# Pacing of the adaLN weight loads around the look-ahead weight tiles and the norm crossing

A Trainium2 kernel in Tile, reviewed for correctness before it was run.

## The reference

~~~python
import jax, jax.numpy as jnp
from jax import lax
import numpy as np
D_MODEL = 2048
BATCH = 1
SEQ = 256
DEPTH = 2
N_MIXERS = 2
N_HEADS = 16
HEAD_DIM = D_MODEL // N_HEADS
ROT_DIM = HEAD_DIM // 4
ROPE_THETA = 500000.0
EPS = 1e-6
A_KV_HEADS = 4
IDX_HEADS = 16
IDX_DIM = 64
IDX_ROT_DIM = IDX_DIM // 4
IDX_TOPK_MAX = 256
A_QBLOCK = 128
A_IN = N_HEADS * HEAD_DIM + 2 * A_KV_HEADS * HEAD_DIM + IDX_HEADS * IDX_DIM + IDX_DIM + IDX_HEADS
MOBA_BLOCK = 256
MOBA_TOPK = 3
B_QBLOCK = 32
B_IN = 3 * N_HEADS * HEAD_DIM
D_FF = -(-8 * D_MODEL // (3 * 256)) * 256
N_A = (DEPTH + 1) // 2
N_B = DEPTH // 2
kernel_name = "hybrid_dsa_moba_sandwich_adaln"
def rms_norm(x, g):
    xf = x.astype(jnp.float32)
    y = xf * lax.rsqrt(jnp.mean(xf * xf, axis=-1, keepdims=True) + EPS)
    return (y * g.astype(jnp.float32)).astype(x.dtype)
def partial_rope(x, positions, rot_dim):
    half = rot_dim // 2
    inv_freq = ROPE_THETA ** (-jnp.arange(half, dtype=jnp.float32) / half)
    ang = positions.astype(jnp.float32)[:, :, None] * inv_freq
    cos = jnp.cos(ang)[:, :, None, :]
    sin = jnp.sin(ang)[:, :, None, :]
    xf = x.astype(jnp.float32)
    x1 = xf[..., :half]
    x2 = xf[..., half:rot_dim]
    out = jnp.concatenate([x1 * cos - x2 * sin, x2 * cos + x1 * sin, xf[..., rot_dim:]], axis=-1)
    return out.astype(x.dtype)
def dsa_mixer(h, positions, w_in, w_o):
    B, S, _ = h.shape
    sizes = [N_HEADS * HEAD_DIM, A_KV_HEADS * HEAD_DIM, A_KV_HEADS * HEAD_DIM,
             IDX_HEADS * IDX_DIM, IDX_DIM]
    cuts = [int(v) for v in np.cumsum(sizes)]
    q, k, v, qi, ki, wi = jnp.split(h @ w_in, cuts, axis=-1)
    q = partial_rope(q.reshape(B, S, N_HEADS, HEAD_DIM), positions, ROT_DIM)
    k = partial_rope(k.reshape(B, S, A_KV_HEADS, HEAD_DIM), positions, ROT_DIM)
    v = v.reshape(B, S, A_KV_HEADS, HEAD_DIM)
    qi = partial_rope(qi.reshape(B, S, IDX_HEADS, IDX_DIM), positions, IDX_ROT_DIM)
    ki = partial_rope(ki.reshape(B, S, 1, IDX_DIM), positions, IDX_ROT_DIM)[:, :, 0]
    wi = wi.astype(jnp.float32) * (IDX_HEADS ** -0.5 * IDX_DIM ** -0.5)
    n_sel = min(IDX_TOPK_MAX, S // 4)
    rep = N_HEADS // A_KV_HEADS
    scale = HEAD_DIM ** -0.5
    key_pos = jnp.arange(S)
    def block(i):
        start = i * A_QBLOCK
        qpos = start + jnp.arange(A_QBLOCK)
        qb = lax.dynamic_slice_in_dim(q, start, A_QBLOCK, axis=1)
        qib = lax.dynamic_slice_in_dim(qi, start, A_QBLOCK, axis=1)
        wib = lax.dynamic_slice_in_dim(wi, start, A_QBLOCK, axis=1)
        dots = jnp.einsum('bqhd,bsd->bqhs', qib, ki, preferred_element_type=jnp.float32)
        isc = jnp.einsum('bqhs,bqh->bqs', jax.nn.relu(dots), wib)
        causal = key_pos[None, :] <= qpos[:, None]
        isc = jnp.where(causal[None], isc, -jnp.inf)
        _, sel = lax.top_k(isc, n_sel)
        valid = sel <= qpos[None, :, None]
        kg = jax.vmap(lambda kb, ib: kb[ib])(k, sel)
        vg = jax.vmap(lambda vb, ib: vb[ib])(v, sel)
        qg = qb.reshape(B, A_QBLOCK, A_KV_HEADS, rep, HEAD_DIM)
        logits = jnp.einsum('bqgrd,bqkgd->bqgrk', qg, kg, preferred_element_type=jnp.float32) * scale
        logits = jnp.where(valid[:, :, None, None, :], logits, -jnp.inf)
        p = jax.nn.softmax(logits, axis=-1)
        o = jnp.einsum('bqgrk,bqkgd->bqgrd', p.astype(vg.dtype), vg)
        return o.reshape(B, A_QBLOCK, N_HEADS * HEAD_DIM)
    out = lax.map(block, jnp.arange(S // A_QBLOCK))
    out = jnp.transpose(out, (1, 0, 2, 3)).reshape(B, S, N_HEADS * HEAD_DIM)
    return out @ w_o
def moba_mixer(h, positions, w_in, w_o):
    B, S, _ = h.shape
    q, k, v = jnp.split(h @ w_in, 3, axis=-1)
    q = partial_rope(q.reshape(B, S, N_HEADS, HEAD_DIM), positions, ROT_DIM)
    k = partial_rope(k.reshape(B, S, N_HEADS, HEAD_DIM), positions, ROT_DIM)
    v = v.reshape(B, S, N_HEADS, HEAD_DIM)
    nb = -(-S // MOBA_BLOCK)
    pad = nb * MOBA_BLOCK - S
    kp = jnp.pad(k, ((0, 0), (0, pad), (0, 0), (0, 0)))
    vp = jnp.pad(v, ((0, 0), (0, pad), (0, 0), (0, 0)))
    kblk = kp.reshape(B, nb, MOBA_BLOCK, N_HEADS, HEAD_DIM)
    vblk = vp.reshape(B, nb, MOBA_BLOCK, N_HEADS, HEAD_DIM)
    kmean = jnp.mean(kblk.astype(jnp.float32), axis=2)
    k_bh = jnp.transpose(kblk, (0, 3, 1, 2, 4))
    v_bh = jnp.transpose(vblk, (0, 3, 1, 2, 4))
    n_sel = min(MOBA_TOPK, nb)
    scale = HEAD_DIM ** -0.5
    blk_ids = jnp.arange(nb)
    bi = jnp.arange(B)[:, None, None, None]
    hi = jnp.arange(N_HEADS)[None, None, :, None]
    def block(i):
        start = i * B_QBLOCK
        qpos = start + jnp.arange(B_QBLOCK)
        j = start // MOBA_BLOCK
        qb = lax.dynamic_slice_in_dim(q, start, B_QBLOCK, axis=1)
        gate = jnp.einsum('bqhd,bnhd->bqhn', qb.astype(jnp.float32), kmean)
        gate = jnp.where((blk_ids < j)[None, None, None, :], gate, -jnp.inf)
        _, sel = lax.top_k(gate, n_sel)
        sel_valid = sel < j
        kg = k_bh[bi, hi, sel]
        vg = v_bh[bi, hi, sel]
        past = jnp.einsum('bqhd,bqhnkd->bqhnk', qb, kg, preferred_element_type=jnp.float32) * scale
        past = jnp.where(sel_valid[..., None], past, -jnp.inf).reshape(B, B_QBLOCK, N_HEADS, n_sel * MOBA_BLOCK)
        own_k = lax.dynamic_slice_in_dim(kp, j * MOBA_BLOCK, MOBA_BLOCK, axis=1)
        own_v = lax.dynamic_slice_in_dim(vp, j * MOBA_BLOCK, MOBA_BLOCK, axis=1)
        own = jnp.einsum('bqhd,bkhd->bqhk', qb, own_k, preferred_element_type=jnp.float32) * scale
        own_pos = j * MOBA_BLOCK + jnp.arange(MOBA_BLOCK)
        own = jnp.where((own_pos[None, :] <= qpos[:, None])[None, :, None, :], own, -jnp.inf)
        p = jax.nn.softmax(jnp.concatenate([past, own], axis=-1), axis=-1)
        p_past = p[..., :n_sel * MOBA_BLOCK].reshape(B, B_QBLOCK, N_HEADS, n_sel, MOBA_BLOCK).astype(vg.dtype)
        p_own = p[..., n_sel * MOBA_BLOCK:].astype(own_v.dtype)
        o = (jnp.einsum('bqhnk,bqhnkd->bqhd', p_past, vg)
             + jnp.einsum('bqhk,bkhd->bqhd', p_own, own_v))
        return o.reshape(B, B_QBLOCK, N_HEADS * HEAD_DIM)
    out = lax.map(block, jnp.arange(S // B_QBLOCK))
    out = jnp.transpose(out, (1, 0, 2, 3)).reshape(B, S, N_HEADS * HEAD_DIM)
    return out @ w_o
def swiglu(h, w_in, w_out):
    u, g = jnp.split(h @ w_in, 2, axis=-1)
    return (jax.nn.silu(g) * u) @ w_out
def setup_inputs(seed: int = 0) -> dict:
    key = jax.random.key(seed)
    ks = jax.random.split(key, 13)
    f32 = jnp.float32
    hd = N_HEADS * HEAD_DIM
    x = jax.random.normal(ks[0], (BATCH, SEQ, D_MODEL), f32)
    c = jax.random.normal(ks[1], (BATCH, D_MODEL), f32)
    start = jax.random.randint(ks[2], (BATCH, 1), 0, 4096, dtype=jnp.int32)
    positions = start + jnp.arange(SEQ, dtype=jnp.int32)[None, :]
    a_w_in = jax.random.normal(ks[3], (N_A, D_MODEL, A_IN), f32) * D_MODEL ** -0.5
    a_w_o = jax.random.normal(ks[4], (N_A, hd, D_MODEL), f32) * hd ** -0.5
    b_w_in = jax.random.normal(ks[5], (N_B, D_MODEL, B_IN), f32) * D_MODEL ** -0.5
    b_w_o = jax.random.normal(ks[6], (N_B, hd, D_MODEL), f32) * hd ** -0.5
    ada_w = jax.random.normal(ks[7], (DEPTH, D_MODEL, 6 * D_MODEL), f32) * (0.5 * D_MODEL ** -0.5)
    ada_b = jax.random.normal(ks[8], (DEPTH, 6 * D_MODEL), f32) * 0.01
    norm_g = 1.0 + 0.02 * jax.random.normal(ks[9], (DEPTH, 4, D_MODEL), f32)
    ffn_w_in = jax.random.normal(ks[10], (DEPTH, D_MODEL, 2 * D_FF), f32) * D_MODEL ** -0.5
    ffn_w_out = jax.random.normal(ks[11], (DEPTH, D_FF, D_MODEL), f32) * D_FF ** -0.5
    return {"x": x, "c": c, "positions": positions,
            "a_w_in": a_w_in, "a_w_o": a_w_o, "b_w_in": b_w_in, "b_w_o": b_w_o,
            "ada_w": ada_w, "ada_b": ada_b, "norm_g": norm_g,
            "ffn_w_in": ffn_w_in, "ffn_w_out": ffn_w_out}
def reference(x, c, positions, a_w_in, a_w_o, b_w_in, b_w_o, ada_w, ada_b, norm_g, ffn_w_in, ffn_w_out):
    c_act = jax.nn.silu(c)
    for i in range(DEPTH):
        mod = (c_act @ ada_w[i] + ada_b[i])[:, None, :]
        sh1, sc1, g1, sh2, sc2, g2 = jnp.split(mod, 6, axis=-1)
        h = rms_norm(x, norm_g[i, 0]) * (1 + sc1) + sh1
        if i % N_MIXERS == 0:
            y = dsa_mixer(h, positions, a_w_in[i // 2], a_w_o[i // 2])
        else:
            y = moba_mixer(h, positions, b_w_in[i // 2], b_w_o[i // 2])
        x = x + g1 * rms_norm(y, norm_g[i, 1])
        h = rms_norm(x, norm_g[i, 2]) * (1 + sc2) + sh2
        y = swiglu(h, ffn_w_in[i], ffn_w_out[i])
        x = x + g2 * rms_norm(y, norm_g[i, 3])
    return x
_drawn_inputs = setup_inputs
def setup_inputs(seed=0):
    import zlib
    import numpy as np
    out = dict(_drawn_inputs(seed))
    spreads = {}
    factors = {}
    for name, (base, spread) in spreads.items():
        noise = np.random.default_rng([zlib.crc32(name.encode()), seed]).standard_normal(out[name].shape)
        drawn = base * np.exp(spread * noise) if base else spread * noise
        out[name] = __import__('jax').numpy.asarray(drawn.astype(out[name].dtype))
    for name, factor in factors.items():
        out[name] = (out[name] * factor).astype(out[name].dtype)
    return out
~~~

## The kernel before

This version deadlocked:

~~~text
DeadlockException: Deadlock detected!
Tile ada_3866 (needed by I-3867, InstDMACopy from kernel.py::126) is waiting for a slot of tag 'ada' (without tag= or offset=, a tile's tag is its name) of pool 'wp' (bufs=2); all of that tag's slots are held by ada_3820, ada_3825.
Tile raw_4309 (needed by I-4310, InstDMACopy from kernel.py::206) is waiting for a slot of tag 'raw' (without tag= or offset=, a tile's tag is its name) of pool 'wp' (bufs=5); all of that tag's slots are held by raw_4191, raw_4197, raw_4250, raw_4256, raw_4303.
If the tiles on a line above must be live at the same time, raise bufs= for their tag or give some of them another tag.
  line 833, in kernel: with tile.TileContext(nc) as tc, ExitStack() as ctx:
~~~

~~~python
from contextlib import ExitStack
from functools import cached_property
import numpy as np
import concourse.bass as bass
import concourse.tile as tile
from concourse import mybir
F32 = mybir.dt.float32
F32R = mybir.dt.float32r
I32 = mybir.dt.int32
AF = mybir.ActivationFunctionType
ALU = mybir.AluOpType
AX = mybir.AxisListType
D = 2048
S = 256
P = 128
KT = D // P
DEPTH = 2
N_HEADS = 16
HD = 128
ROT = 32
KV = 4
IH = 16
ID = 64
IROT = 16
TOPK = 64
DFF = 5632
FT = DFF // P
CUTS = (0, 8, 15, 22)
EPS = 1e-6
APART = 4
WARM = 10
THETA = 500000.0
QSCALE = float(HD ** -0.5)
ISCALE = float(IH ** -0.5 * ID ** -0.5)
NEG = -3.0e38
RS = 9.0 / 64.0
GONE = -3.4e38
TWO_PI_HI = 6.28125
TWO_PI_MID = float(np.float32(2 * np.pi - 6.28125).view(np.uint32).__and__(np.uint32(0xFFFFE000)).view(np.float32))
TWO_PI_LO = float(np.float32(2 * np.pi - 6.28125 - TWO_PI_MID))
INV_2PI = float(np.float32(1.0 / (2 * np.pi)))
ROUND_MAGIC = 12582912.0
PI_SAFE = 3.1415925
def trunk(ctx, tc, xT, xn, c, c_cols, pos, consts, mod_b, gains, ada, ada_rows, a_small, a_in, a_o, b_in, b_o, f_in, f_out, out):
    nc = tc.nc
    V, A, T, G = nc.vector, nc.scalar, nc.tensor, nc.gpsimd
    one = ctx.enter_context(tc.tile_pool(name="one", bufs=1))
    blk = ctx.enter_context(tc.tile_pool(name="blk", bufs=20))
    wp = ctx.enter_context(tc.tile_pool(name="wp", bufs=4))
    tmp = ctx.enter_context(tc.tile_pool(name="tmp", bufs=4))
    sm = ctx.enter_context(tc.tile_pool(name="sm", bufs=3))
    psum = ctx.enter_context(tc.tile_pool(name="psum", bufs=5, space=bass.MemoryType.PSUM))
    dram = ctx.enter_context(tc.tile_pool(name="dram", bufs=1, space=bass.MemoryType.DRAM))
    psum_a = ctx.enter_context(tc.tile_pool(name="psum_a", bufs=3, space=bass.MemoryType.PSUM))
    def big(dt=F32, shape=(P, 2, 512)):
        return blk.tile(list(shape), dt, tag="blk", name="blk")
    def t2(shape=(P, 2, 256), dt=F32):
        return tmp.tile(list(shape), dt, tag="t2", name="t2")
    def t1(w=S):
        return tmp.tile([P, w], F32, tag="t1", bufs=8, name="t1")
    def soft(shape):
        return tmp.tile(shape, F32, tag="soft", bufs=3, name="soft")
    def bank():
        return psum_a.tile([P, 512], F32, tag="bank", name="bank")
    def acc():
        return psum.tile([P, 512], F32, tag="acc", name="acc")
    c_b = one.tile([P, D], F32, name="c_b")
    c_row = wp.tile([P, D], F32, tag="ada", bufs=2, name="ada")
    nc.sync.dma_start(c_row[0:1, :], c)
    ones_m = one.tile([P, P], F32, name="ones_m")
    V.memset(ones_m, 1.0 / D)
    x_tile = one.tile([P, KT * S], F32, name="x")
    x = x_tile.rearrange("p (k s) -> p k s", k=KT)
    x_tok = x_tile.rearrange("p (t d) -> p t d", t=2)
    for j in range(0, KT, 4):
        nc.sync.dma_start(x[:, j:j + 4, :], xT[:, j:j + 4, :])
    for i in range(4):
        cb = acc()
        T.matmul(cb, ones_m[0:1, :], c_row[0:1, 512 * i:512 * i + 512], start=True, stop=True)
        A.activation(c_b[:, 512 * i:512 * i + 512], cb, AF.Silu, scale=float(D))
    modraw = one.tile([P, DEPTH * 6 * KT], F32, name="modraw")
    modlate = one.tile([P, 2 * KT], F32, name="modlate")
    def small_inputs():
        modb = one.tile([P, DEPTH * 6 * KT], F32, name="modb")
        nc.sync.dma_start(modb, mod_b)
        gain = one.tile([P, DEPTH * 4 * KT], F32, name="gain")
        nc.sync.dma_start(gain, gains)
        cst = one.tile([P, 4], F32, name="cst")
        nc.sync.dma_start(cst, consts)
        c_col = one.tile([P, KT], F32, name="c_col")
        nc.sync.dma_start(c_col, c_cols)
        A.activation(c_col, c_col, AF.Silu)
        return modb, gain, cst, c_col
    jp = t2((P, P))
    G.iota(jp, pattern=[[1, P]], base=0, channel_multiplier=-1, allow_small_or_imprecise_dtypes=True)
    ident = one.tile([P, P], F32, name="ident")
    V.tensor_scalar(ident, jp, 0.0, None, op0=ALU.is_equal)
    scaled_ident = one.tile([P, P], F32, name="scaled_ident")
    V.tensor_scalar(scaled_ident, ident, RS, None, op0=ALU.mult)
    tri1 = one.tile([P, S], F32, name="tri1")
    V.memset(tri1[:, :P], 0.0)
    tri = tri1[:, P:]
    V.tensor_scalar(tri, jp, 0.0, NEG, op0=ALU.is_gt, op1=ALU.mult)
    def rope_tables(col, cos_t, sin_t):
        posi = tmp.tile([P, S], I32, tag="t2", name="posi")
        nc.sync.dma_start(posi, pos.to_broadcast([P, S]))
        ang = t2((P, S))
        V.tensor_copy(ang, posi)
        V.tensor_scalar(ang, ang, cst[:, col:col + 1], None, op0=ALU.mult)
        n = t2((P, S))
        V.tensor_scalar(n, ang, INV_2PI, ROUND_MAGIC, op0=ALU.mult, op1=ALU.add)
        V.tensor_scalar(n, n, ROUND_MAGIC, None, op0=ALU.subtract)
        for part in (TWO_PI_HI, TWO_PI_MID, TWO_PI_LO):
            V.scalar_tensor_tensor(ang, n, -part, ang, op0=ALU.mult, op1=ALU.add)
        V.tensor_scalar(ang, ang, PI_SAFE, -PI_SAFE, op0=ALU.min, op1=ALU.max)
        A.activation(sin_t, ang, AF.Sin)
        A.activation(n, ang, AF.Sin, scale=0.5)
        V.tensor_mul(n, n, n)
        V.tensor_scalar(cos_t, n, -2.0, 1.0, op0=ALU.mult, op1=ALU.add)
        V.tensor_scalar(sin_t, sin_t, cst[:, col + 1:col + 2], None, op0=ALU.mult)
    def mod_col(layer, part, j):
        i = (layer * 6 + part) * KT + j
        return slice(i, i + 1)
    def ada_tile(layer, part, j):
        w = wp.tile([P, D], F32, tag="ada", bufs=2, name="ada")
        nc.sync.dma_start(w, ada[layer, part * KT + j])
        V.scalar_tensor_tensor(w, w, 1.0, c_b, op0=ALU.mult, op1=ALU.mult,
                               accum_out=modraw[:, mod_col(layer, part, j)])
    def ada_halves(part, j):
        for i, sums in enumerate((modraw, modlate)):
            w = big(F32, (P, D // 2))
            nc.sync.dma_start(w, ada[0, part * KT + j, :, i * (D // 2):(i + 1) * (D // 2)])
            V.scalar_tensor_tensor(w, w, 1.0, c_b[:, i * (D // 2):(i + 1) * (D // 2)], op0=ALU.mult, op1=ALU.mult,
                                   accum_out=sums[:, mod_col(0, part, j)])
    row_bank = []
    def ada_row_tile(layer, part, k):
        w = wp.tile([P, D], F32, tag="ada", bufs=2, name="ada")
        nc.sync.dma_start(w, ada_rows[k])
        if k == 0:
            row_bank.append(acc())
        b = row_bank[-1]
        for q in range(4):
            T.matmul(b[32 * q:32 * q + 32, :], c_col[:, k:k + 1].to_broadcast([P, 32]), w[:, 512 * q:512 * q + 512],
                     start=k == 0, stop=k == KT - 1, tile_position=(0, 32 * q))
        if k < KT - 1:
            return
        rows = t2((P, 512))
        A.activation(rows, b, AF.Copy)
        tb = bank()
        for i in range(4):
            T.transpose(tb[:, i * P:(i + 1) * P], rows[:, i * P:(i + 1) * P], ident)
        i = (layer * 6 + part) * KT
        V.tensor_copy(modraw[:, i:i + KT].rearrange("p (q i) -> p q i", q=4),
                      tb.rearrange("p (i q z) -> p q i z", i=4, q=4)[:, :, :, 0])
    class Pace:
        queue = []
        rate = 0.0
        due = 0.0
        ahead = False
    def ada_steps(n):
        for _ in range(min(n, len(Pace.queue))):
            fn, *args = Pace.queue.pop(0)
            fn(*args)
    def pace(parts, rate):
        assert not Pace.queue, len(Pace.queue)
        Pace.queue = [(ada_tile, layer_, p, j) for layer_, p in parts for j in range(KT)]
        Pace.rate, Pace.due = rate, 0.0
    def tick(dma):
        Pace.due += Pace.rate
        while Pace.due >= 1.0 and Pace.queue:
            Pace.due -= 1.0
            with tc.issue_after(dma.ins):
                ada_steps(1)
    def cols(t, layer, part, per):
        i = (layer * per + part) * KT
        return t[:, i:i + KT]
    def scale_cols(layer, part, norm):
        out = sm.tile([P, KT], F32, tag="cols", name="cols", bufs=8)
        V.tensor_add(out, cols(modraw, layer, part, 6), cols(modb, layer, part, 6))
        V.scalar_tensor_tensor(out, out, 1.0, cols(gain, layer, norm, 4), op0=ALU.add, op1=ALU.mult)
        return out
    def shift_cols(layer, part):
        out = sm.tile([P, KT], F32, tag="cols", name="cols", bufs=8)
        V.tensor_add(out, cols(modraw, layer, part, 6), cols(modb, layer, part, 6))
        return out
    def gate_cols(layer, part, norm):
        out = sm.tile([P, KT], F32, tag="cols", name="cols", bufs=8)
        V.tensor_add(out, cols(modraw, layer, part, 6), cols(modb, layer, part, 6))
        V.tensor_mul(out, out, cols(gain, layer, norm, 4))
        return out
    def row_of(col):
        b = bank()
        T.transpose(b[:KT, :P], col, ident)
        sb = sm.tile([KT, P], F32, tag="row", name="row", bufs=1)
        A.activation(sb, b[:KT, :P], AF.Copy, scale=RS)
        d = dram.tile([1, D], F32, tag="row", name="row_d", bufs=2)
        nc.sync.dma_start(d.rearrange("o (k p) -> (o k) p", p=P), sb)
        halves = [big(F32, (P, D // 2)) for _ in range(2)]
        for i, half in enumerate(halves):
            nc.sync.dma_start(half, d[:, i * (D // 2):(i + 1) * (D // 2)].to_broadcast([P, D // 2]))
        return [halves[g // 2][:, 512 * (g % 2):512 * (g % 2) + 512] for g in range(4)]
    def split(dst_hi, dst_lo, src):
        return A.activation(dst_hi, src, AF.Copy), V.tensor_sub(dst_lo, src, dst_hi)
    def load_split(src, kk, width, own=None, after=None):
        raw = wp.tile([P, kk, width], F32, tag="raw", bufs=5, name="raw")
        dma = nc.sync.dma_start(raw, src)
        if own == "blk":
            hi, lo = (big(F32R, (P, kk, width)) for _ in range(2))
        elif own == "ada":
            both = wp.tile([P, 2, kk, width], F32R, tag="ada", bufs=2, name="ada")
            hi, lo = both[:, 0], both[:, 1]
        else:
            hi = wp.tile([P, kk, width], F32R, tag="hi", bufs=4, name="hi")
            lo = wp.tile([P, kk, width], F32R, tag="lo", bufs=4, name="lo")
        if after:
            with tc.issue_after(after[0].ins):
                A.activation(hi, raw, AF.Copy)
            with tc.issue_after(after[1].ins):
                V.tensor_sub(lo, raw, hi)
        elif Pace.ahead:
            with tc.high_priority(offset=100):
                split(hi, lo, raw)
        else:
            split(hi, lo, raw)
        if not own and not after:
            tick(dma)
        return hi, lo
    class Group:
        def __init__(self, srcs, kk, widths, hs, half=False, new=acc, lone=False):
            self.srcs, self.kk, self.widths, self.hs, self.half = srcs, kk, widths, hs, half
            self.lone = lone
            if half and lone:
                self.acc = [new()[:, :S] for _ in widths]
            elif half:
                self.banks = [new() for _ in widths[::2]]
                self.acc = [self.banks[i // 2][:w, (i % 2) * S:(i % 2 + 1) * S] for i, w in enumerate(widths)]
            else:
                self.acc = [new() for _ in widths]
            self.nk = kk * len(srcs)
        def part(self, i, fs, hi, lo):
            def each():
                for f in fs:
                    o = sum(self.widths[:f])
                    for r in range(self.kk):
                        k = i * self.kk + r
                        yield f, self.acc[f], self.widths[f], k, self.hs(k), hi[:, r, o:o + self.widths[f]], lo[:, r, o:o + self.widths[f]]
            def wide(ends):
                for f, a, w, k, h, w_hi, _ in each():
                    if (k == self.nk - 1) == ends:
                        T.matmul(a[:w, :], w_hi, h, start=k == 0, stop=k == self.nk - 1)
            if self.half:
                for f, a, w, k, h, w_hi, w_lo in each():
                    first = k == 0 and (self.lone or f % 2 == 0)
                    T.matmul(a, w_hi, h[:, :S], start=first, stop=False, skip_group_check=True)
                    T.matmul(a, w_hi, h[:, S:], start=False, stop=False, skip_group_check=True)
                for f, a, w, k, h, w_hi, w_lo in each():
                    T.matmul(a, w_lo, h[:, :S], start=False, stop=k == self.nk - 1, skip_group_check=True)
                return
            wide(False)
            for f, a, w, k, h, _, w_lo in each():
                T.matmul(a[:w, S:], w_lo, h[:, :S], start=False, stop=False)
            wide(True)
        def load(self, i, own=None, after=None):
            return load_split(self.srcs[i], self.kk, sum(self.widths), own, after)
        def step(self, i, halves=None):
            hi, lo = halves or self.load(i)
            self.part(i, range(len(self.widths)), hi, lo)
        def run(self, apart=1):
            n = len(self.srcs) - apart
            for i in range(n):
                self.step(i)
            last = [load_split(self.srcs[i], self.kk, sum(self.widths)) for i in range(n, n + apart)]
            for f in range(len(self.widths)):
                for i, (hi, lo) in enumerate(last):
                    self.part(n + i, [f], hi, lo)
            return self
    def evac(dst, g, f, scale=1.0):
        a, w = g.acc[f], g.widths[f]
        if g.half:
            A.activation(dst, a, AF.Copy, scale=scale)
            return
        r = t1()
        A.activation(r[:w], a[:w, S:], AF.Copy, scale=scale)
        if scale == 1.0:
            V.tensor_add(dst, a[:w, :S], r[:w])
        else:
            V.scalar_tensor_tensor(dst, a[:w, :S], scale, r[:w], op0=ALU.mult, op1=ALU.add)
    class TokenGroup:
        def __init__(self, srcs, kk, hs, new=(acc, acc)):
            self.srcs, self.kk, self.hs, self.new = srcs, kk, hs, new
            self.nk = kk * len(srcs)
        @cached_property
        def accs(self):
            return [f() for f in self.new]
        def load(self, i, own=None, after=None):
            return load_split(self.srcs[i], self.kk, 512, own, after)
        def part(self, i, ts, hi, lo):
            for t in ts:
                for r in range(self.kk):
                    k = i * self.kk + r
                    h = self.hs(k)
                    for c in (0, S):
                        T.matmul(self.accs[t], h[:, c + t * P:c + (t + 1) * P], hi[:, r, :],
                                 start=k == 0 and c == 0, stop=False)
            for t in ts:
                for r in range(self.kk):
                    k = i * self.kk + r
                    T.matmul(self.accs[t], self.hs(k)[:, t * P:(t + 1) * P], lo[:, r, :],
                             start=False, stop=k == self.nk - 1)
        def step(self, i, halves=None):
            hi, lo = halves or self.load(i)
            self.part(i, range(2), hi, lo)
        def run(self, apart=0, waiting=()):
            n = len(self.srcs) - apart
            for i in range(n):
                self.step(i)
                while i == 1 and waiting:
                    waiting.pop(0)()
            self.left = [(i, *self.load(i)) for i in range(n, len(self.srcs))]
            return self
        def close(self, t):
            for i, hi, lo in self.left:
                self.part(i, [t], hi, lo)
        def warm(self, other, n):
            i, hi, _ = self.left[-1]
            for r in range(n):
                T.matmul(other.accs[0], self.hs(i * self.kk)[:, :P], hi[:, 0, :], start=True, stop=True)
        def out(self):
            v = big()
            for t in range(2):
                A.activation(v[:, t, :], self.accs[t], AF.Copy)
            return v
    def rsqrt_cols(v, n=2):
        y = sm.tile([P, n], F32, tag="ny", name="ny", bufs=5)
        z = sm.tile([P, n], F32, tag="nu", name="nu")
        m = sm.tile([P, n], F32, tag="nm", name="nm")
        V.tensor_scalar(y.bitcast(I32), v.bitcast(I32), -0.5, 1597463007.0, op0=ALU.mult, op1=ALU.add)
        V.tensor_scalar(m, v, RS, None, op0=ALU.mult)
        for w in (v, m):
            for t in range(n):
                c = slice(t, t + 1)
                V.scalar_tensor_tensor(z[:, c], y[:, c], w[:, c], y[:, c], op0=ALU.mult, op1=ALU.mult)
            V.scalar_tensor_tensor(z, z, -10.0 / 3.0, z, op0=ALU.add, op1=ALU.mult)
            end = V.scalar_tensor_tensor(y, z, 5.0, y, op0=ALU.add, op1=ALU.mult)
        return y, end
    def by_token(y):
        rb = bank()
        for t in range(2):
            T.matmul(rb[:, t * P:(t + 1) * P], y[:, t:t + 1].to_broadcast([P, P]), scaled_ident, start=True, stop=True)
        r = tmp.tile([P, S], F32, tag="r", bufs=1, name="r")
        A.activation(r, rb[:, :S], AF.Copy)
        return r
    def pick(ps, i):
        return ps.rearrange("p (t c) -> p t c", t=4)[:, 2 * i:2 * i + 2, 0]
    def sum_rows(ps, i, sq, start=True, stop=True):
        for t in range(2):
            T.matmul(ps[:, (2 * i + t) * P:(2 * i + t + 1) * P], sq[:, t * P:(t + 1) * P], ones_m,
                     start=start and t == 0, stop=stop and t == 1, skip_group_check=True)
    def bc(r, n):
        return r[:, None, :].to_broadcast([P, n, S])
    def x_norm():
        ps = bank()
        for j in range(0, KT, 2):
            sq = t2()
            A.activation(sq, x[:, j:j + 2, :], AF.Square)
            V.tensor_add(sq[:, 0, :], sq[:, 0, :], sq[:, 1, :])
            sum_rows(ps, 0, sq[:, 0, :], j == 0, j == KT - 2)
        v = sm.tile([P, 2], F32, tag="x2", bufs=1, name="x2")
        V.tensor_scalar(v, pick(ps, 0), EPS, None, op0=ALU.add)
        return by_token(rsqrt_cols(v)[0]), v
    class Tail:
        def __init__(self, g_c, x2=None):
            self.row, self.x2, self.y = row_of(g_c), x2, None
            self.st = sm.tile([P, 6, 4], F32, tag="st", name="st", bufs=2)
            self.r1, self.r2 = [None] * 2, [None] * 2
        def take(self, g, grp, ts=(0, 1), kept=None):
            if self.y is None:
                self.y = kept or [big() for _ in range(4)]
            for t in ts:
                self.one(g, t, grp.accs[t], kept)
            if g == 2:
                n = 2 if self.x2 is None else 6
                self.three = sm.tile([P, 6], F32, tag="three", name="three", bufs=2)
                V.tensor_reduce(self.three[:, :n], self.st[:, :n, 0:3], axis=AX.X, op=ALU.add)
                V.tensor_scalar(self.three[:, 0:2], self.three[:, 0:2], D * EPS, None, op0=ALU.add)
        def one(self, g, t, y, kept):
            out = self.y[g][:, t, :]
            if kept:
                s = t2((P, 512))
                V.tensor_add(s, y, out)
                y = s
            sums = [self.st[:, 2 * i + t, g:g + 1] for i in range(3)]
            A.activation(t2((P, 512)), y, AF.Square, accum_out=sums[0])
            V.tensor_mul(out, y, self.row[g])
            if self.x2 is not None:
                V.scalar_tensor_tensor(t2((P, 512)), out, 1.0, x_tok[:, t, 512 * g:512 * g + 512], op0=ALU.mult,
                                       op1=ALU.mult, accum_out=sums[1])
                A.activation(t2((P, 512)), out, AF.Square, accum_out=sums[2])
        def total(self, i, t, scale):
            v = sm.tile([P, 1], F32, tag="tot%d" % i, name="tot")
            n = 2 * i + t
            V.tensor_scalar(v, self.st[:, n, 3:4], self.three[:, n:n + 1], scale, op0=ALU.add, op1=ALU.mult)
            return v
        def norms(self, t):
            r1, end = rsqrt_cols(self.total(0, t, 1.0 / D), 1)
            self.r1[t] = r1
            if self.x2 is None:
                return end
            xy, gg = self.total(1, t, 2.0 / D), self.total(2, t, 1.0 / D)
            v = sm.tile([P, 1], F32, tag="nv", name="nv")
            V.scalar_tensor_tensor(v, gg, r1, xy, op0=ALU.mult, op1=ALU.add)
            V.scalar_tensor_tensor(v, v, r1, self.x2[:, t:t + 1], op0=ALU.mult, op1=ALU.add)
            V.tensor_scalar(v, v, EPS, None, op0=ALU.max)
            self.r2[t], end = rsqrt_cols(v, 1)
            return end
        def add_to_x(self, t, f, w):
            xs = x_tok[:, t, f:f + w]
            y = self.y[f // 512][:, t, f % 512:f % 512 + w]
            V.scalar_tensor_tensor(xs, y, self.r1[t], xs, op0=ALU.mult, op1=ALU.add)
            return xs
        def finish(self, grp, kept):
            n = 2
            grp.close(0)
            self.take(3, grp, [0], kept)
            end = self.norms(0)
            grp.close(1)
            sums = [acc() for _ in range(n)]
            for g in range(n):
                T.matmul(sums[g], ident, x_tok[:, 1, 512 * g:512 * g + 512], start=True, stop=False)
            with tc.issue_after(end.ins):
                self.take(3, grp, [1], kept)
                self.norms(1)
            for t in range(2):
                if t:
                    diag = t1()[:, :P]
                    V.tensor_scalar(diag, ident, self.r1[1], None, op0=ALU.mult)
                for g in range(4):
                    xs = x_tok[:, t, 512 * g:512 * g + 512]
                    if t and g < n:
                        T.matmul(sums[g], diag, self.y[g][:, t, :], start=False, stop=True)
                        A.activation(xs, sums[g], AF.Copy)
                    else:
                        self.add_to_x(t, 512 * g, 512)
                    nc.sync.dma_start(out[t * P:(t + 1) * P, 512 * g:512 * g + 512], xs)
    def ahead(groups):
        h = []
        gs = groups(lambda k: h[k // 2][:, k % 2, :])
        return h, gs, [[g.load(jj, own=own) for g in gs] for jj, own in enumerate(("ada", "blk"))]
    def cross(tail, last, kept, first, a_c, s_c, squares):
        h, gs, halves = first
        a_r = sm.tile([P, KT], F32, tag="cols", name="cols", bufs=8)
        V.tensor_scalar(a_r, a_c, RS, None, op0=ALU.mult)
        scaled = {}
        def unit(jj, t):
            w = 256 if jj < 2 else 512
            if w == 256 or jj % 2 == 0:
                xs = tail.add_to_x(t, 256 * jj, w)
                scaled[t] = t1() if w == 256 else t2((P, 512))
                A.activation(scaled[t], xs, AF.Copy, scale=tail.r2[t])
            b = bank()
            for i in range(2):
                c = P * i + (256 * jj) % w
                T.transpose(b[:, i * P:(i + 1) * P], scaled[t][:, c:c + P], ident)
            if t == 0:
                h.append(big(F32R))
            f = t1().rearrange("p (i s) -> p i s", i=2)
            c, d = (slice(2 * jj + i, 2 * jj + i + 1) for i in range(2))
            V.tensor_scalar(f[:, 0, :], b[:, :P], a_r[:, c], s_c[:, c], op0=ALU.mult, op1=ALU.add)
            A.activation(f[:, 1, :], b[:, P:2 * P], AF.Identity, scale=a_r[:, d], bias=s_c[:, d])
            return split(h[jj][:, :, t * P:(t + 1) * P], h[jj][:, :, S + t * P:S + (t + 1) * P], f)
        def parts(jj, t):
            for g, hl in zip(gs, halves[jj]):
                g.part(jj, [t], *hl)
        last.close(0)
        tail.take(3, last, [0], kept)
        end = tail.norms(0)
        unit(0, 0)
        last.close(1)
        last.warm(gs[0], WARM)
        with tc.issue_after(end.ins):
            tail.take(3, last, [1], kept)
        before = unit(1, 0)
        parts(0, 0)
        parts(1, 0)
        end = tail.norms(1)
        after = unit(0, 1)
        with tc.issue_after(end.ins):
            before = [before, unit(1, 1)]
        parts(0, 1)
        parts(1, 1)
        for jj in range(2, KT // 2):
            halves.append([g.load(jj, after=after if jj == 2 else None) for g in gs])
            for t in range(2):
                with tc.issue_after(before[t][1].ins):
                    before[t] = unit(jj, t)
            for t in range(2):
                parts(jj, t)
        x2 = None
        if squares:
            sx = sm.tile([P, 2, 4], F32, tag="sx", name="sx", bufs=1)
            for t in range(2):
                for g in range(4):
                    A.activation(t2((P, 512)), x_tok[:, t, 512 * g:512 * g + 512], AF.Square, accum_out=sx[:, t, g:g + 1])
            x2 = sm.tile([P, 2], F32, tag="x2", bufs=1, name="x2")
            V.tensor_reduce(x2, sx, axis=AX.X, op=ALU.add)
            V.tensor_scalar(x2, x2, 1.0 / D, EPS, op0=ALU.mult, op1=ALU.add)
        return h, gs, x2
    SWAP16 = [(i + 16) % 32 for i in range(32)]
    SWAP8 = [(i + 8) % 16 if i < 16 else i for i in range(32)]
    def rope_heads(t):
        q, s, u = t1(), t1(), t1()
        for j in range(4):
            A.activation(q[ROT * j:ROT * (j + 1), :], t[0:ROT, j, :], AF.Copy)
        V.stream_shuffle(out=s, in_=q, mask=SWAP16)
        V.tensor_mul(s, s, sin_q)
        V.tensor_mul(u, q, cos_q)
        V.tensor_add(u, u, s)
        for j in range(4):
            A.activation(t[0:ROT, j, :], u[ROT * j:ROT * (j + 1), :], AF.Copy)
    def rope_index(t, m):
        s = t2()[:, :m, :]
        V.stream_shuffle(out=s, in_=t, mask=SWAP8)
        V.tensor_mul(s, s, bc(sin_i, m))
        u = t2()[:, :m, :]
        V.tensor_mul(u, t, bc(cos_i, m))
        V.tensor_add(t, u, s)
    def attend(q, v, heads, o_tiles, mask0, mask1):
        o_tiles += [big(F32R) for _ in range(2)]
        first = bank()
        for n, (qi, kt, vc, h) in enumerate(heads):
            T.matmul(first[:, n * P:(n + 1) * P], q[:, qi, 0:P], kt[:, 0:P], start=True, stop=True)
        second = []
        for half in range(2):
            b = bank()
            for n in range(2):
                qi, kt, vc, h = heads[2 * half + n]
                T.matmul(b[:, n * S:(n + 1) * S], q[:, qi, P:2 * P], kt, start=True, stop=True)
            second.append(b)
        def softmax(ps, m, width, mask):
            p = soft([P, m, width])
            mx = sm.tile([P, m], F32, tag="mx", name="mx")
            rs = sm.tile([P, m], F32, tag="rs", name="rs")
            for i in range(m):
                V.tensor_tensor_reduce(p[:, i, :], ps[:, i * width:(i + 1) * width], mask, 1.0, NEG, ALU.add, ALU.max,
                                       mx[:, i:i + 1])
            V.tensor_scalar(mx, mx, -1.0, None, op0=ALU.mult)
            for i in range(m):
                A.activation(p[:, i, :], p[:, i, :], AF.Exp, bias=mx[:, i:i + 1], accum_out=rs[:, i:i + 1])
            V.reciprocal(rs, rs)
            for i in range(m):
                A.activation(p[:, i, :], p[:, i, :], AF.Copy, scale=rs[:, i:i + 1])
            return p
        p0 = softmax(first, 4, P, mask0)
        for half in range(2):
            p1 = softmax(second[half], 2, S, mask1)
            for n in range(2):
                qi, kt, vc, h = heads[2 * half + n]
                pt = bank()
                T.transpose(pt[:, 0:P], p0[:, 2 * half + n, :], ident)
                T.transpose(pt[:, P:2 * P], p1[:, n, 0:P], ident)
                T.transpose(pt[:, 2 * P:3 * P], p1[:, n, P:2 * P], ident)
                ps = tmp.tile([P, 3 * P], F32, tag="pT", bufs=2, name="pT")
                A.activation(ps, pt[:, :3 * P], AF.Copy)
                o = bank()
                T.matmul(o[:, 0:S], v[:, 0, vc], ps[:, 0:S], start=True, stop=False)
                T.matmul(o[:, P:S], v[:, 1, vc], ps[:, S:S + P], start=False, stop=True)
                dst = o_tiles[h // 2]
                split(dst[:, h % 2, :S], dst[:, h % 2, S:], o[:, :S])
    def ffn_groups(layer, which):
        return lambda hs: [TokenGroup([f_in[layer, n, i] for i in range(KT // 2)], 2, hs) for n in which]
    def activate(grp, act):
        uts = []
        for t in range(2):
            gt, ut = t1(), t1()
            A.activation(gt, grp.accs[t][:, 256:], AF.Silu)
            V.tensor_mul(ut, grp.accs[t][:, :256], gt)
            uts.append(ut)
        def turn():
            b = bank()
            for t in range(2):
                for i in range(2):
                    T.transpose(b[:, i * S + t * P:i * S + (t + 1) * P], uts[t][:, i * P:(i + 1) * P], ident)
            split(act[:, :, :S], act[:, :, S:], b.rearrange("p (i s) -> p i s", i=2))
        return turn
    def ffn(layer, h, first, tail, groups=None):
        hs = lambda k: h[k // 2][:, k % 2, :]
        ready = list(first)
        parts = list(zip(CUTS, CUTS[1:]))
        kept = []
        for n, (start, end) in enumerate(parts):
            acts, waiting = [], []
            for i in range(start, end):
                grp = ready.pop(0) if ready else ffn_groups(layer, [i])(hs)[0].run(waiting=waiting)
                acts.append(big(F32R))
                waiting.append(activate(grp, acts[-1]))
            ends = n == len(parts) - 1
            if ends:
                tail = tail()
            for g in range(4):
                if ends and g == 3 and groups:
                    then = ahead(groups)
                grp = TokenGroup([f_out[layer, g, i] for i in range(start, end)], 2,
                                 lambda k: acts[k // 2][:, k % 2, :]).run(APART if ends and g == 3 else 0, waiting)
                if ends and g < 3:
                    tail.take(g, grp, kept=kept)
                elif not ends:
                    if n == 0:
                        kept.append(big())
                    for t in range(2):
                        if n == 0:
                            A.activation(kept[g][:, t, :], grp.accs[t], AF.Copy)
                        else:
                            V.tensor_add(kept[g][:, t, :], grp.accs[t], kept[g][:, t, :])
        return tail, grp, kept, groups and then
    def ada_in(jj):
        for j in (2 * jj, 2 * jj + 1):
            for p in (1, 0):
                ada_halves(p, j)
    ada_in(0)
    modb, gain, cst, c_col = small_inputs()
    r, x2 = x_norm()
    cos_q = one.tile([P, S], F32, name="cos_q")
    sin_q = one.tile([P, S], F32, name="sin_q")
    h = []
    hs = lambda k: h[k // 2][:, k % 2, :]
    grp_i = [Group([a_in[n, i] for i in range(8)], 2, [P] * 4, hs, half=True) for n in range(2)]
    grp_k = Group([a_in[2, i] for i in range(8)], 2, [P] * 4, hs, half=True, new=bank)
    grp_v = TokenGroup([a_in[3, i] for i in range(8)], 2, hs, (acc, bank))
    qi_t = [big(F32, (P, 4, S)) for _ in range(2)]
    for jj in range(KT // 2):
        if jj == 2:
            rope_tables(0, cos_q, sin_q)
        if jj == 5:
            index = big(F32, (P, 4, S))
            cos_i, sin_i = index[:, 0, :], index[:, 1, :]
            rope_tables(2, cos_i, sin_i)
        if jj < KT // 2 - 1:
            ada_in(jj + 1)
        j = 2 * jj
        a_c = sm.tile([P, 2], F32, tag="ac", name="ac")
        s_c = sm.tile([P, 2], F32, tag="sc", name="sc")
        cs = slice(KT + j, KT + j + 2)
        V.tensor_add(a_c, modraw[:, cs], modb[:, cs])
        V.tensor_add(s_c, modraw[:, j:j + 2], modb[:, j:j + 2])
        V.tensor_add(a_c, a_c, modlate[:, cs])
        V.tensor_add(s_c, s_c, modlate[:, j:j + 2])
        V.scalar_tensor_tensor(a_c, a_c, 1.0, gain[:, j:j + 2], op0=ALU.add, op1=ALU.mult)
        ht = big(F32R)
        f = t2()
        V.tensor_mul(f, x[:, j:j + 2, :], bc(r, 2))
        for i in range(2):
            A.activation(f[:, i, :], f[:, i, :], AF.Identity, scale=a_c[:, i:i + 1], bias=s_c[:, i:i + 1])
        split(ht[:, :, :S], ht[:, :, S:], f)
        h.append(ht)
        for g in grp_i:
            g.step(jj)
        grp_k.step(jj)
        grp_v.step(jj)
    for i in range(4):
        evac(qi_t[0][:, i, :], grp_i[0], i)
    grp_s = Group([a_small[i] for i in range(2)], 8, [ID + IH], hs, half=True)
    for i in range(2):
        grp_s.step(i)
    Pace.ahead = True
    pace([(0, 4), (0, 3)], 0.75)
    rows = [(ada_row_tile, 0, 2, k) for k in range(KT)]
    Pace.queue = [t for i in range(4) for t in Pace.queue[2 * i:2 * i + 2] + rows[4 * i:4 * i + 4]] + Pace.queue[8:]
    Pace.due = 5.0
    ada_steps(3)
    ki_t = t2()[:, 0:1, :]
    sw = t1()
    evac(sw[0:ID + IH], grp_s, 0)
    nc.sync.dma_start(ki_t[0:ID, 0, :], sw[0:ID])
    nc.sync.dma_start(ki_t[ID:2 * ID, 0, :], sw[0:ID])
    rope_index(ki_t, 1)
    wi_ps = bank()
    for t in range(2):
        T.transpose(wi_ps[:, t * IH:(t + 1) * IH], sw[ID:ID + IH, t * P:(t + 1) * P], ident[ID:ID + IH, ID:ID + IH])
    wi = sm.tile([P, 2 * IH], F32, tag="wi", bufs=1, name="wi")
    A.activation(wi, wi_ps[:, :2 * IH], AF.Copy, scale=ISCALE)
    for n in range(2):
        for i in range(4):
            if n:
                evac(qi_t[n][:, i, :], grp_i[n], i)
        for i in (0, 2):
            rope_index(qi_t[n][:, i:i + 2, :], 2)
    k_t = big(F32, (P, 4, S))
    for i in range(4):
        evac(k_t[:, i, :], grp_k, i)
    v_t = grp_v.out()
    masks = []
    for t in range(2):
        width = (t + 1) * P
        isc = index[:, 2 + t, :width]
        for quad in range(IH // 4):
            for i in range(2):
                b = bank()
                for n in range(2):
                    pair = 2 * quad + n
                    T.matmul(b[:, n * width:(n + 1) * width],
                             qi_t[pair // 4][i * ID:(i + 1) * ID, pair % 4, t * P:(t + 1) * P],
                             ki_t[i * ID:(i + 1) * ID, 0, :width], start=True, stop=True)
                rl = t2((P, 2, width))
                A.activation(rl, b[:, :2 * width].rearrange("p (m w) -> p m w", m=2), AF.Relu)
                for n in range(2):
                    col = t * IH + 2 * (2 * quad + n) + i
                    if quad == 0 and i == 0 and n == 0:
                        V.tensor_scalar(isc, rl[:, 0, :], wi[:, col:col + 1], None, op0=ALU.mult)
                    else:
                        V.scalar_tensor_tensor(isc, rl[:, n, :], wi[:, col:col + 1], isc, op0=ALU.mult, op1=ALU.add)
        V.tensor_add(isc[:, t * P:], isc[:, t * P:], tri)
        for _ in range(TOPK // 8):
            m8 = sm.tile([P, 8], F32, tag="m8", name="m8")
            V.max(out=m8, in_=isc)
            V.match_replace(out=isc, in_to_replace=m8, in_values=isc, imm_value=GONE)
        V.tensor_scalar(isc, isc, -3.35e38, NEG, op0=ALU.is_gt, op1=ALU.mult)
        V.tensor_tensor(isc[:, t * P:], isc[:, t * P:], tri, op=ALU.min)
        masks.append(isc)
    for t in range(2):
        nc.sync.dma_start(x_tok[:, t, :], xn[t * P:(t + 1) * P, :])
    rope_heads(k_t)
    o_t = []
    for hg in range(4):
        q_t = big(F32, (P, 4, S))
        g = Group([a_in[4 + hg, i] for i in range(8)], 2, [P] * 4, hs, half=True).run()
        for i in range(4):
            evac(q_t[:, i, :], g, i, QSCALE)
        rope_heads(q_t)
        attend(q_t, v_t,
               [(i, k_t[:, hg, :], slice(hg * HD, (hg + 1) * HD), 4 * hg + i) for i in range(4)],
               o_t, *masks)
    def out_proj(w, o_t, tail, groups):
        for g in range(4):
            if g == 3:
                first = ahead(groups)
            grp = TokenGroup([w[g, i] for i in range(8)], 2, lambda k: o_t[k // 2][:, k % 2, :]).run(APART if g == 3 else 0)
            if g < 3:
                tail.take(g, grp)
        return tail, grp, None, first
    Pace.ahead = False
    Pace.rate = 0.5
    end = out_proj(a_o, o_t, Tail(gate_cols(0, 2, 1), x2), ffn_groups(0, (0, 1)))
    h, first, x2 = cross(*end, scale_cols(0, 4, 2), shift_cols(0, 3), True)
    pace([(0, 5), (1, 1), (1, 0), (1, 2)], 0.36)
    def v_groups(which):
        return lambda hs: [TokenGroup([b_in[8 + n, i] for i in range(8)], 2, hs) for n in which]
    end = ffn(0, h, first, lambda: Tail(gate_cols(0, 5, 3), x2), v_groups((0, 1)))
    def b_group(n, hs, new=acc):
        return Group([b_in[n, i] for i in range(8)], 2, [P] * 4, hs, new=new)
    h, first, x2 = cross(*end, scale_cols(1, 1, 0), shift_cols(1, 0), True)
    hs = lambda k: h[k // 2][:, k % 2, :]
    pace([(1, 4), (1, 3)], 0.5)
    o_t = []
    v_ready = [g.out() for g in first]
    for hg in range(4):
        k_t = big(F32, (P, 4, S))
        q_t = big(F32, (P, 4, S))
        g = b_group(4 + hg, hs).run()
        for i in range(4):
            evac(k_t[:, i, :], g, i)
        rope_heads(k_t)
        g = b_group(hg, hs).run()
        for i in range(4):
            evac(q_t[:, i, :], g, i, QSCALE)
        rope_heads(q_t)
        v_t = v_ready.pop(0) if v_ready else v_groups([hg])(hs)[0].run().out()
        attend(q_t, v_t,
               [(i, k_t[:, i, :], slice(i * HD, (i + 1) * HD), 4 * hg + i) for i in range(4)],
               o_t, tri, tri1)
    end = out_proj(b_o, o_t, Tail(gate_cols(1, 2, 1), x2), ffn_groups(1, (0, 1)))
    h, first, _ = cross(*end, scale_cols(1, 4, 2), shift_cols(1, 3), False)
    pace([(1, 5)], 0.12)
    tail, last, kept, _ = ffn(1, h, first, lambda: Tail(gate_cols(1, 5, 3)))
    tail.finish(last, kept)
def _chunks(w, kk=2):
    k, n = w.shape
    return np.ascontiguousarray(w.reshape(k // (P * kk), kk, P, n // 512, 512).transpose(3, 0, 2, 1, 4))
def _columns(v):
    return np.ascontiguousarray(v.reshape(-1, P).T)
def _constants():
    out = np.zeros((P, 4), np.float32)
    def fill(col, base, half):
        f = np.float32(THETA) ** (-np.arange(half, dtype=np.float32) / np.float32(half))
        out[base:base + half, col] = f
        out[base + half:base + 2 * half, col] = f
        out[base:base + half, col + 1] = -1.0
        out[base + half:base + 2 * half, col + 1] = 1.0
    for n in range(P // ROT):
        fill(0, ROT * n, ROT // 2)
    fill(2, 0, IROT // 2)
    fill(2, ID, IROT // 2)
    return out
def kernel(x, c, positions, a_w_in, a_w_o, b_w_in, b_w_o, ada_w, ada_b, norm_g, ffn_w_in, ffn_w_out):
    import concourse.bacc as bacc
    from concourse.bass_utils import run_bass_kernel_spmd
    x, c, positions, a_w_in, a_w_o, b_w_in, b_w_o, ada_w, ada_b, norm_g, ffn_w_in, ffn_w_out = (
        np.asarray(v) for v in
        (x, c, positions, a_w_in, a_w_o, b_w_in, b_w_o, ada_w, ada_b, norm_g, ffn_w_in, ffn_w_out))
    aw = a_w_in[0]
    n_q, n_kv, n_qi = N_HEADS * HD, KV * HD, IH * ID
    q0, k0, v0, i0 = 0, n_q, n_q + n_kv, n_q + 2 * n_kv
    ki0 = i0 + n_qi
    a_in = _chunks(np.concatenate([aw[:, i0:ki0], aw[:, k0:v0], aw[:, v0:i0], aw[:, q0:k0]], axis=1))
    a_small = np.ascontiguousarray(aw[:, ki0:ki0 + ID + IH].reshape(2, 8, P, ID + IH).transpose(0, 2, 1, 3))
    f_in = []
    for l in range(DEPTH):
        u = ffn_w_in[l][:, :DFF].reshape(D, DFF // 256, 1, 256)
        g = ffn_w_in[l][:, DFF:].reshape(D, DFF // 256, 1, 256)
        f_in.append(_chunks(np.concatenate([u, g], axis=2).reshape(D, 2 * DFF)))
    f_out = [_chunks(ffn_w_out[l]) for l in range(DEPTH)]
    arrays = {
        "xT": np.ascontiguousarray(x[0].T.reshape(KT, P, S).transpose(1, 0, 2)),
        "xn": np.ascontiguousarray(x[0]),
        "c": np.ascontiguousarray(c),
        "c_cols": _columns(c),
        "pos": np.ascontiguousarray(positions),
        "consts": _constants(),
        "mod_b": _columns(ada_b),
        "gains": _columns(norm_g),
        "ada": np.ascontiguousarray(ada_w.transpose(0, 2, 1)).reshape(DEPTH, 6 * KT, P, D),
        "ada_rows": np.ascontiguousarray(ada_w[0].reshape(KT, P, 6, D)[:, :, 2, :]),
        "a_small": a_small,
        "a_in": a_in,
        "a_o": _chunks(a_w_o[0]),
        "b_in": _chunks(b_w_in[0]),
        "b_o": _chunks(b_w_o[0]),
        "f_in": np.stack(f_in),
        "f_out": np.stack(f_out),
    }
    nc = bacc.Bacc("TRN2", target_bir_lowering=False, num_devices=1)
    args = [nc.dram_tensor(n, a.shape, mybir.dt.from_np(a.dtype), kind="ExternalInput").ap() for n, a in arrays.items()]
    out = nc.dram_tensor("out", (S, D), F32, kind="ExternalOutput").ap()
    with tile.TileContext(nc) as tc, ExitStack() as ctx:
        trunk(ctx, tc, *args, out)
    r = run_bass_kernel_spmd(nc, [arrays], core_ids=[0])
    return np.asarray(r.results[0]["out"])[None]
~~~

## The change

The kernel streams adaLN weight tiles between the main weight loads, at a rate set by `Pace`. The look-ahead loads in `ahead` borrow both slots of tag `ada`, and the previous version deadlocked when a paced adaLN tile asked for one of those slots. The change adds a `Pace.held` flag that `ahead` raises, so no paced tile is issued while the borrowed slots are in use. `cross` clears the flag from its second loop trip on, and pacing then resumes.

~~~diff
--- before.py
+++ after.py
@@ -156,8 +156,9 @@
         queue = []
         rate = 0.0
         due = 0.0
         ahead = False
+        held = False
     def ada_steps(n):
         for _ in range(min(n, len(Pace.queue))):
             fn, *args = Pace.queue.pop(0)
             fn(*args)
@@ -221,9 +222,9 @@
             with tc.high_priority(offset=100):
                 split(hi, lo, raw)
         else:
             split(hi, lo, raw)
-        if not own and not after:
+        if not Pace.held:
             tick(dma)
         return hi, lo
     class Group:
         def __init__(self, srcs, kk, widths, hs, half=False, new=acc, lone=False):
@@ -444,8 +445,9 @@
                     nc.sync.dma_start(out[t * P:(t + 1) * P, 512 * g:512 * g + 512], xs)
     def ahead(groups):
         h = []
         gs = groups(lambda k: h[k // 2][:, k % 2, :])
+        Pace.held = True
         return h, gs, [[g.load(jj, own=own) for g in gs] for jj, own in enumerate(("ada", "blk"))]
     def cross(tail, last, kept, first, a_c, s_c, squares):
         h, gs, halves = first
         a_r = sm.tile([P, KT], F32, tag="cols", name="cols", bufs=8)
@@ -488,8 +490,9 @@
             before = [before, unit(1, 1)]
         parts(0, 1)
         parts(1, 1)
         for jj in range(2, KT // 2):
+            Pace.held = jj == 2
             halves.append([g.load(jj, after=after if jj == 2 else None) for g in gs])
             for t in range(2):
                 with tc.issue_after(before[t][1].ins):
                     before[t] = unit(jj, t)
~~~

## The check

The check is the build for the chip, then a run in the instruction-level simulator with its race detector on. The run must end, and the outputs must be finite and agree with the reference within bounds. The ways it can end:

A. it passes
B. a data race: two accesses to the same memory (SBUF, PSUM or DRAM) that nothing orders, a PSUM bank conflict among them
C. a semaphore race: a wait that different increments can meet, or an increment or clear that is not ordered with a wait and can change what the wait sees
D. deadlock or hang: instructions wait on each other for ever, whether the build finds the cycle, the simulator stops, or the run times out
E. NaN or inf turns up in an output or on the way
F. wrong values: finite, but they differ from the reference by more than the check allows
G. a read of memory that was never written or still holds another tile's data, or an access out of bounds
H. the build refuses the kernel: no space, an operand or instruction that the hardware rules do not allow, or a check of the builder such as low-precision accumulation
I. the chip stops the program with an error

## The review, before the run

**The old deadlock.** `ahead` loads two groups with own="ada", which fills both slots of tag `ada` (bufs=2). The slots come free only after `parts(0, 1)` in `cross`. The paced tiles issued by the last `out_proj` run wrote `modraw` columns that `shift_cols(0, 3)` reads. `unit` needs that result, and `parts` needs `unit`, so the cycle closed. With `Pace.held = True` those ticks are gone, so no paced tile queues behind the borrowed slots before `parts`. In `cross`, jj == 2 is held and jj >= 3 ticks. For its slot an `ada_tile` there waits for `parts(0, *)` or for an earlier paced tile, and in `cross` only a later paced tile waits for its slot. That cycle is closed.

**Queue count, first stretch.** The suppressed ticks were doing work, so the queue has to be counted again.
- `pace([(0, 4), (0, 3)], 0.75)` makes 32 tiles and the rows add 16, giving 48. `ada_steps(3)` leaves 45.
- `Pace.due = 5.0`, and the four query groups make 4 × 8 = 32 loads. 5 + 32 × 0.75 = 29 pops leave 16.
- At rate 0.5, `out_proj` g = 0, 1, 2 makes 24 loads. 12 pops leave 4, with `due` at exactly 0.
- For g == 3, the old code ticked 8 times and popped the last 4. Now `ahead` has raised `held` before `run(APART)`, so there are 0 pops and 4 tiles remain.

The queue ends with part 3 in order of j, so the four left are (0, 3) with j = 12..15. They are the only writers of those `modraw` columns.

**Who reads them.** The call `cross(*end, scale_cols(0, 4, 2), shift_cols(0, 3), True)` evaluates `shift_cols` before `cross` starts. `shift_cols` runs `V.tensor_add(out, cols(modraw, layer, part, 6), ...)` over all 16 columns. The four missing tiles are traced only in `cross` at jj = 3..6 (two loads × 0.5 = one pop per trip). Tile sees a read followed by a later write, so it makes the late write wait for the read; it cannot move the write forward. `modraw` has no memset and no other writer for these columns, so the add reads never-written SBUF, which the simulator holds as NaN.

The NaN lands in `s_c[:, 12:16]`. `unit(6, t)` and `unit(7, t)` apply it as the shift, so `h[6]` and `h[7]` are NaN. The FFN contraction then spreads it to every token and feature.

**The builder's assertion does not catch it.** The four late pops empty the queue before the next `pace`, so `assert not Pace.queue` holds.

**Other stretches, safe.**
- 64 tiles at 0.36 need 178 ticks. The first two FFN parts give 80 + 84, and the third part's input groups give 56 more before `tail()` and `ahead`. All are written before use.
- 32 tiles at 0.5 need 64 ticks. Layer 1 attention gives 64 + 16 = 80 before `out_proj`.
- 16 tiles at 0.12 need 134 ticks. The first two parts of the last FFN give 164.
- The gate columns (0, 2) from `ada_row_tile` lie in the first 24 queue entries, and 32 are consumed before `Tail` reads them.
- `held` is False again when `cross` ends, since the last trip sets it to `jj == 2`.

**Slots and PSUM.** Around the first crossing, tag `blk` holds at most `o_t` 8, rows 2, `y` 4, look-ahead 4 and two `h` tiles, which is 20 of 20; the last `o_t` tile frees after `last.warm`. `acc` has 5 slots. `accs` are lazy and take slots at first write, and `last.accs[0]` frees after `take`, so the sixth can follow. The change touches no matmul flags, shapes or dtypes. Tile orders the DMA and engine accesses, so no race or semaphore fault is visible.

**Least trusted place:** `shift_cols(0, 3)` before the first `cross`, with four of its sixteen source columns not yet produced. The root is a read of unwritten memory. Since the simulator fills such memory with NaN, the first visible sign should be a NaN out of that vector add.

A 3%, B 1%, C 1%, D 6%, E 58%, F 3%, G 25%, H 2%, I 1%

Forecast: E

## The result

The version read memory that it had not written, or went out of bounds.

~~~text
RuntimeError: Attempt to read data for sbuf tensor modraw_100 (id: 10) accessed memory that's partially uninitialized
~~~

## The repair

A later version passed the same check. Against the failing version:

~~~diff
--- before.py
+++ after.py
@@ -741,7 +741,7 @@
                 tail.take(g, grp)
         return tail, grp, None, first
     Pace.ahead = False
-    Pace.rate = 0.5
+    Pace.rate = 0.7
     end = out_proj(a_o, o_t, Tail(gate_cols(0, 2, 1), x2), ffn_groups(0, (0, 1)))
     h, first, x2 = cross(*end, scale_cols(0, 4, 2), shift_cols(0, 3), True)
     pace([(0, 5), (1, 1), (1, 0), (1, 2)], 0.36)
~~~

## Why

**The lines.** `ahead` now executes `Pace.held = True`. `load_split` calls `tick(dma)` only under `if not Pace.held:`. `out_proj` calls `ahead(groups)` at g == 3, before that trip's own `run(APART ...)`, and the flag is cleared only inside `cross`, at jj == 3. So the eight loads of the g == 3 run no longer pop any adaLN tile. `Pace.rate = 0.5` had relied on those eight ticks.

**The count.**
- `pace([(0, 4), (0, 3)], 0.75)` makes 32 tiles and the rows add 16, giving 48. `ada_steps(3)` leaves 45.
- With `Pace.due = 5.0`, the 32 loads of the four query groups bring `due` to 5 + 24 = 29. That is 29 pops, leaving 16: all of part 3, since part 3 stands last in the queue.
- `out_proj` at g = 0, 1, 2 makes 24 loads at 0.5, so 12 pops. These write j = 0..11.
- g == 3 is held and pops nothing. Before the change its eight ticks would have popped the last four.

Four tiles stay queued: (0, 3) with j = 12..15. By `mod_col` they are the only writers of `modraw` columns 60..63.

**The read.** The arguments of `cross(*end, scale_cols(0, 4, 2), shift_cols(0, 3), True)` are evaluated before its body. `shift_cols(0, 3)` adds `cols(modraw, 0, 3, 6)`, which is columns 48..63. Twelve are written and four are not, which fits "partially uninitialized". The four missing tiles are popped one per trip at jj = 3..6 of `cross`. In code order that is after the read, so Tile makes those writes wait for the read. `modraw` has no memset.

The late pops empty the queue before the next `pace`, so `assert not Pace.queue` stays silent.

**The repair.** Its one changed line is `Pace.rate = 0.7`. The 24 loads of g = 0, 1, 2 then bring `due` to 16.8. The sixteenth pop falls on load 23 (16.1), so part 3 is complete before `ahead` raises the flag and before `shift_cols` reads it. This cures the read; it does not hide it. The smallest rate that gives 16 pops in 24 ticks is 2/3, so the margin is one load.

The `held` lines are unchanged in the version that passed. The failing version had also reached a read of data instead of stopping with the build's deadlock, so the flag does remove the earlier deadlock. `Pace.ahead = False` is unchanged and plays no part.

The cure rests on a count and nothing in the code enforces it. Calling `ada_steps(len(Pace.queue))` in `ahead` before the look-ahead loads would tie it to the queue itself (not run).

**Not settled.** The message names `modraw_100` but neither the instruction nor the columns. That the read is the one in `shift_cols(0, 3)` comes from the count, and from the fact that the repair changes only the pops of this stretch.

## On a chip

Yes, by the code: nothing there would stop the add in `shift_cols`, so it would take whatever SBUF held in four columns of `modraw` and base the shift of 512 of the 2048 features in layer 0's feed-forward input on it. What SBUF would hold there, and so how wrong the output would be, nothing shown says.

## The review in hindsight

The review named the cause exactly and chose another letter. The step that decided it was recounting the work that the suppressed ticks had done: "Now `ahead` has raised `held` before `run(APART)`, so there are 0 pops and 4 tiles remain." It then found the reader in the arguments of `cross`, and saw why the late pops come too late and why the assertion stays quiet.

The slip is in the last step: "Since the simulator fills such memory with NaN, the first visible sign should be a NaN out of that vector add." This assumed that the read itself would go through and only its result would be caught. The run stopped at the read. The review's own sentence, "The root is a read of unwritten memory", already described case G, and the read comes before any value it could produce. With the question being how the version fails first, that order pointed to G over E. G was given 25 percent.

The counts for the other three pacing stretches hold up, and the version that passed leaves those stretches unchanged.

## What to carry to other kernels

When a change suppresses or delays a paced side stream, count what the suppressed steps used to produce, and check that every consumer still comes after its producers in code order. A check that the queue is empty at the next refill does not cover consumers that read earlier. After removing a deadlock by withholding work, look for where that work is now done, and raise the rate or drain the queue before the withheld stretch. In the simulator a read of never-written memory can stop the run at the read itself, before any NaN reaches a result.
